# A change to a kernel

A Trainium2 kernel in Tile for eight cores. Each change is traced through the code before it is run; then its result is given, and at the end why.

## The inputs

From the reference program:

~~~python
D_MODEL = 2048
BATCH = 1
SEQ = 512
DEPTH = 1
MIX_WIDTH = D_MODEL
DIFF_WIDTH = MIX_WIDTH // 2
MLA_WIDTH = MIX_WIDTH - DIFF_WIDTH
DH_DIFF = 64
DV_DIFF = 2 * DH_DIFF
H_DIFF = DIFF_WIDTH // DV_DIFF
QK_NOPE = 128
QK_ROPE = 64
QK_HEAD = QK_NOPE + QK_ROPE
V_MLA = 128
H_MLA = MLA_WIDTH // V_MLA
Q_LORA = 512
KV_LORA = 256
ROPE_THETA = 10000.0
D_FF = ((8 * D_MODEL + 3 * 256 - 1) // (3 * 256)) * 256
REL_BUCKETS = 32
REL_MAX_DIST = 128
Q_BLOCK = 128
EPS = 1e-6
Q_DIFF_COLS = H_DIFF * 2 * DH_DIFF
K_DIFF_COLS = H_DIFF * 2 * DH_DIFF
V_DIFF_COLS = H_DIFF * DV_DIFF
IN_COLS = Q_DIFF_COLS + K_DIFF_COLS + V_DIFF_COLS + Q_LORA + KV_LORA + QK_ROPE
kernel_name = "hybrid_diffattn_mla_adaln_encoder"
_drawn_inputs = setup_float32
def setup_float32(seed: int = 0) -> dict:
    key = jax.random.key(0)
    ks = jax.random.split(key, 24)
    f32 = jnp.float32
    L = DEPTH
    def w(k, shape, fan_in, scale=1.0):
        return jax.random.normal(k, shape, f32) * (scale * fan_in ** -0.5)
    def gain(k, shape):
        return 1.0 + 0.02 * jax.random.normal(k, shape, f32)
    return {
        "x": jax.random.normal(ks[0], (BATCH, SEQ, D_MODEL), f32),
        "c": jax.random.normal(ks[1], (BATCH, D_MODEL), f32),
        "rel_bias": 0.5 * jax.random.normal(ks[2], (REL_BUCKETS, H_DIFF), f32),
        "w_ada": w(ks[3], (L, D_MODEL, 6 * D_MODEL), D_MODEL, 0.5),
        "b_ada": 0.1 * jax.random.normal(ks[4], (L, 6 * D_MODEL), f32),
        "g_norm1": gain(ks[5], (L, D_MODEL)),
        "w_in": w(ks[6], (L, D_MODEL, IN_COLS), D_MODEL),
        "g_q_diff": gain(ks[7], (L, DH_DIFF)),
        "g_k_diff": gain(ks[8], (L, DH_DIFF)),
        "lambda_vecs": 0.1 * jax.random.normal(ks[9], (L, 4, DH_DIFF), f32),
        "g_subln": gain(ks[10], (L, DV_DIFF)),
        "g_q_a": gain(ks[11], (L, Q_LORA)),
        "w_q_b": w(ks[12], (L, Q_LORA, H_MLA * QK_HEAD), Q_LORA),
        "g_kv_a": gain(ks[13], (L, KV_LORA)),
        "w_kv_b": w(ks[14], (L, KV_LORA, H_MLA * (QK_NOPE + V_MLA)), KV_LORA),
        "g_q_mla": gain(ks[15], (L, QK_HEAD)),
        "g_k_mla": gain(ks[16], (L, QK_HEAD)),
        "w_out": w(ks[17], (L, MIX_WIDTH, D_MODEL), MIX_WIDTH),
        "g_norm2": gain(ks[18], (L, D_MODEL)),
        "w_gate": w(ks[19], (L, D_MODEL, D_FF), D_MODEL),
        "w_up": w(ks[20], (L, D_MODEL, D_FF), D_MODEL),
        "w_down": w(ks[21], (L, D_FF, D_MODEL), D_FF),
    }
def setup_float32(seed=0):
    import zlib
    import numpy as np
    out = dict(_drawn_inputs(seed))
    spreads = {}
    factors = {'rel_bias': 3.503,
     'g_norm1': 8.0,
     'g_q_diff': 8.0,
     'g_k_diff': 8.0,
     'lambda_vecs': 8.0,
     'g_subln': 24.239,
     'g_q_a': 8.0,
     'w_q_b': 3.462,
     'g_kv_a': 8.0,
     'g_q_mla': 8.0,
     'g_k_mla': 8.0,
     'g_norm2': 8.0}
    for name, (base, spread) in spreads.items():
        noise = np.random.default_rng([zlib.crc32(name.encode()), seed]).standard_normal(out[name].shape)
        drawn = base * np.exp(spread * noise) if base else spread * noise
        out[name] = __import__('jax').numpy.asarray(drawn.astype(out[name].dtype))
    for name, factor in factors.items():
        out[name] = (out[name] * factor).astype(out[name].dtype)
    return out
def setup_inputs():
    return {k: jnp.asarray(v).astype(jnp.bfloat16) for k, v in setup_float32(0).items()}
~~~

## The kernel

This version passes the check below. Parts that the changes do not touch are left out, as marked.

~~~python
import math
import numpy as np
import ml_dtypes
from concourse import mybir
import concourse.bass as bass
from concourse.expressions import smin
AF = mybir.ActivationFunctionType
ALU = mybir.AluOpType
AX = mybir.AxisListType
BF = mybir.dt.bfloat16
F32 = mybir.dt.float32
FH = mybir.dt.float16
G = [list(range(8))]
EPS = 1e-6
S, D, FF = 512, 2048, 5632
FC = FF // 8
BUCKET_STEPS = [1, 2, 3, 4, 5, 6, 7, 8, 12, 16, 23, 32, 46, 64, 91]
SYNC = mybir.DependencyInfo(mybir.DependencyClass.Sync, mybir.DependencyReason.DATA)
def input_shard_spec():
    e8 = ("core_a", "core_b", "hbm")
    return {
        "rel_bias": (None, e8),
# ... lines 23 to 31 left out
def _consts():
    bf = ml_dtypes.bfloat16
    p = np.arange(128)
    ident = np.eye(128)
    blk = (p[:, None] // 64 == p[None, :] // 64).astype(np.float64)
    ones = np.ones((128, 128))
    perm = np.zeros((128, 128))
    for m in range(64):
        perm[64 + m, m] = 1.0
        perm[64 + (m + 32) % 64, 64 + m] = 1.0
    dup = (p[:, None] % 64 == p[None, :] % 64).astype(np.float64)
    flip = np.eye(128)[::-1]
    cb = np.concatenate([ident, blk, ones, perm, dup, flip], axis=1).astype(bf)
    rel = np.arange(1024) - 511
    buck = sum((np.abs(rel) >= t).astype(np.int64) for t in BUCKET_STEPS) + np.where(rel > 0, 16, 0)
    onehot = -(np.arange(32)[:, None] == buck[None, :]).astype(np.float64)
    inv = (1.0 / (10000.0 ** (np.arange(0, 64, 2, dtype=np.float32) / np.float32(64)))).astype(np.float32)
    ang = inv[:, None] * np.arange(S, dtype=np.float32)[None, :]
    c, s = np.cos(ang), np.sin(ang)
    cs = np.concatenate([c, c, -s, s], axis=0).astype(np.float32)
    return cb, onehot.astype(bf), cs
def kernel(tc, ins, outs):
    nc = tc.nc
    out = outs[0]
    cb_np, oh_np, cs_np = _consts()
    d_cb = nc.inline_tensor(cb_np, name="k_cb")
    d_oh = nc.inline_tensor(oh_np, name="k_oh")
    d_cs = nc.inline_tensor(cs_np, name="k_cs")
    d_f = nc.dram_tensor("k_f", [1, 1024], BF)
    KB = 1024
    from contextlib import ExitStack
    es = ExitStack()
    big = es.enter_context(tc.sbuf_pool(name="big", bufs=1))
    per = es.enter_context(tc.sbuf_pool(name="per", bufs=1))
    psum = es.enter_context(tc.psum_pool(name="psum", bufs=8))
    def B(shape, dt, off, name):
        return big.tile(shape, dt, name=name, offset=off)
    def P(shape, dt, name):
        return per.tile(shape, dt, name=name)
    def PS(shape, name, dt=F32):
        return psum.tile(shape, dt, name=name, tag="b")
    lat_g = B([128, 8, 512], FH, 0, "lat_g")
    at_gd = B([128, 8, 512], BF, 8 * KB, "at_gd")
    at_gm = [B([128, 8, 256], BF, (16 + 4 * h) * KB, f"at_gm{h}") for h in range(2)]
    A0 = 80 * KB
    x_sb = B([128, 4, 2048], BF, A0, "x_sb")
    hT = B([128, 16, 512], FH, A0 + 16 * KB, "hT")
    wl = B([128, 16, 128], BF, A0 + 32 * KB, "wl")
    wq = B([128, 16, 128], BF, A0 + 36 * KB, "wq")
    wk = B([128, 16, 128], BF, A0 + 40 * KB, "wk")
    wv = B([128, 16, 128], BF, A0 + 44 * KB, "wv")
    ada_off = [A0 + 48 * KB, A0 + 56 * KB, A0 + 64 * KB, 72 * KB]
    cb = P([128, 768], BF, "cb")
    ident, blk, ones, perm, dup, flip = [cb[:, i * 128:(i + 1) * 128] for i in range(6)]
    cs = P([128, 512], F32, "cs")
    identH = P([128, 128], FH, "identH")
    identF = P([128, 128], F32, "identF")
    onesF = P([128, 128], F32, "onesF")
    colA = P([128, 32], F32, "colA")
    colB = P([128, 13], F32, "colB")
    AB = P([128, 2], F32, "AB")
    Ag = P([128, 8, 2], F32, "Ag")
    B1g = P([128, 8, 2], FH, "B1g")
    B2 = P([128, 2], F32, "B2")
    B2g = P([128, 8, 2], F32, "B2g")
    A2 = P([128, 2], F32, "A2")
    gt1 = P([128, 2], F32, "gt1")
# ... lines 99 to 103 left out
    nlam = P([128, 1], F32, "nlam")
    mega = es.enter_context(ExitStack())
    att = mega.enter_context(tc.sbuf_pool(name="att", bufs=1))
    def T(shape, dt, name, tag=None, bufs=None):
        return att.tile(shape, dt, name=name, tag=tag or name, bufs=bufs)
    rot = {}
    def RT(shape, dt, name, base, size, n):
        c = rot.get(name, 0)
        rot[name] = c + 1
        return B(shape, dt, base + size * (c % n), f"{name}_{c}")
    dma_hist = []
    depth = [4]
    def paced(out_, in_):
        d = nc.sync.dma_start(out=out_, in_=in_)
        if len(dma_hist) >= depth[0]:
            tc.add_manual_dep(d.ins, dma_hist[-depth[0]].ins.name, SYNC, reason="pace")
        dma_hist.append(d)
        return d
    def load(out_, in_):
        nc.sync.dma_start(out=out_, in_=in_)
    smalls = []
    ET = mybir.EngineType
    order = es.enter_context(ExitStack())
    order.enter_context(tc.manual_schedule(engines={ET.SP}))
    CE = {ET.PE, ET.Activation, ET.DVE}
    front = ExitStack()
    front.enter_context(tc.manual_schedule(engines=CE))
    nc.scalar.add_instruction(mybir.InstLoadActFuncSet(name=nc.get_next_instruction_name(), act_func_set_id=6, ins=[], outs=[]))
# ... lines 132 to 138 left out
        dma_hist.append(nc.sync.dma_start(out=x_sb[:, t, :], in_=ins["x"][0, t * 128:(t + 1) * 128, :]))
# ... lines 140 to 144 left out
    def load_ada(m, slot, parts=4):
        tl = B([128, 16, 256], BF, ada_off[slot], f"ada{m}")
        ada[m] = tl
        n = 16 // parts
        for h in range(parts):
            if smalls:
                load(*smalls.pop(0))
            paced(tl[:, h * n:(h + 1) * n, :],
                  mod0[h * n * 128:(h + 1) * n * 128, bass.ds(pid * 256 + m * 2048, 256)].rearrange("(t p) c -> p t c", p=128))
    def load_win(tl, base, hs=(0, 4, 8, 12)):
        for h in hs:
            if smalls:
                load(*smalls.pop(0))
            paced(tl[:, h:h + 4, :], win[h * 128:(h + 4) * 128, bass.ds(base, 128)].rearrange("(t p) c -> p t c", p=128))
    wqb = T([128, 4, 192], FH, "wqb")
    wqs = T([128, 4, 128], FH, "wqs")
    wkv = T([128, 2, 256], FH, "wkv")
# ... lines 162 to 171 left out
    def small(out_, in_):
        smalls.append((out_, in_))
# ... lines 174 to 188 left out
    nc.gpsimd.memset(onesF[:], 1.0)
    def rsqrt(dst, src, scale, post=0.0, eps=EPS):
        nc.scalar.activation(dst, src, AF.Ln, scale=scale, bias=eps)
        nc.scalar.activation(dst, dst, AF.Exp, scale=-0.5, bias=post)
    ss = T([128, 4], F32, "ss")
    rs = T([128, 4], F32, "rs")
    def sumsq(eng, t, c0, c1, dst):
        jk = B([128, c1 - c0], BF, 24 * KB + 4 * KB * t + 2 * c0, f"junk{t}_{c0}")
        src = x_sb[:, t, c0:c1]
        if eng == 0:
            nc.scalar.activation(jk[:], src, AF.Square, accum_out=dst)
        else:
            nc.vector.tensor_tensor_reduce(out=jk[:], in0=src, in1=src, scale=1.0, scalar=0.0,
                                           op0=ALU.mult, op1=ALU.add, accum_out=dst)
# ... lines 203 to 216 left out
    def trans(t):
        for h in range(2):
            pt = PS([128, 8, 128], f"pt{t}{h}", BF)
            pts[t, h] = pt
            for k in range(8):
                kk = h * 8 + k
                nc.tensor.transpose(pt[:, k, :], x_sb[:, t, kk * 128:(kk + 1) * 128], ident)
    def ev(t):
        for h in range(2):
            dst = hB[:, h * 8:(h + 1) * 8, t * 128:(t + 1) * 128]
            if h == 0:
                nc.scalar.copy(dst, pts[t, h][:])
            else:
                nc.vector.tensor_copy(dst, pts[t, h][:])
# ... lines 231 to 246 left out
    def matvec(m):
        pm = PS([128, 2], f"pm{m}")
        for j in range(2):
            for k in range(16):
                i_ = nc.tensor.matmul(pm[:, j:j + 1], ada[m][:, k, j * 128:(j + 1) * 128], cT[:, k:k + 1], start=k == 0, stop=k == 15)
                if mv_hook:
                    mv_hook[0](i_)
        return pm
    def modcol(m, dst):
        nc.vector.tensor_tensor(out=dst, in0=matvec(m)[:], in1=bcol(m), op=ALU.add)
    b1g = T([128, 2], F32, "b1g")
    def modscale(m, g, dst):
        nc.vector.scalar_tensor_tensor(out=b1g[:], in0=bcol(m), scalar=1.0, in1=g, op0=ALU.add, op1=ALU.mult)
        pm = matvec(m)
        nc.vector.tensor_tensor(out=dst, in0=pm[:], in1=g, op=ALU.mult)
        nc.vector.tensor_tensor(out=dst, in0=dst, in1=b1g[:], op=ALU.add)
# ... lines 263 to 278 left out
    load(lam_in[:], ins["lambda_vecs"].rearrange("o a b -> o (a b)").to_broadcast([128, 256]))
    paced(wkv[:].bitcast(BF), ins["w_kv_b"][0].rearrange("(t p) c -> p t c", p=128))
    wqb_ld = paced(wqb[:].bitcast(BF), ins["w_q_b"][0].rearrange("(t p) c -> p t c", p=128))
    paced(cs[:], d_cs[:, :])
    load_win(wv, pid * 128 + 2048)
    paced(xsl[:], ins["x"][0, :, bass.ds(pid * 256, 256)].rearrange("(t p) c -> p t c", p=128))
    load_ada(4, 2)
    b2b = P([128, 8, 2], FH, "b2b")
    xA = P([128, 2, 512], F32, "xA")
    gA = P([128, 2], F32, "gA")
    wmh = []
    def fw(f, k):
        if f == 10:
            return wmh[0][:, k, :]
        i = f // 2
        if i < 2:
            return wgu[f % 2, 0][:, k, i * 128:(i + 1) * 128]
        return wgu[f % 2, 1][:, k, (i - 2) * 128:(i - 1) * 128]
    pbf_ = []
    def ffn_bias(f):
        if not pbf_:
            pbf_.append(PS([128, 11], "pbf"))
        for k in range(16):
            nc.tensor.matmul(pbf_[0][:, f:f + 1], fw(f, k), b2b[:, k // 2, k % 2:k % 2 + 1], start=k == 0, stop=k == 15)
    wgu = {}
    rg = dict(replica_groups=G)
    def fill(n):
        p = PS([128, 512], "fill")
        for _ in range(n):
            nc.tensor.matmul(p[:], ident, cb[:, 0:512], start=True, stop=True)
    with tc.collective(shared_outs=[Ag[:], B1g[:], lat_g[:], at_gd[:], at_gm[0][:], at_gm[1][:], B2g[:]], sems=7, **rg) as cc:
        def gather(sem, dst, src, pat="R p f -> S p R f"):
            n = cc.remote_dma_broadcast_einops(dst, src, remote_sem=cc.sems[sem], repeat=pat)
            cc.wait_inc(cc.sems[sem], n, acquire=[dst])
        gather(0, Ag[:], AB[:, 0:2])
        prs_ = PS([128, 512], "prs")
        def rs_row(t):
            dr = T([128, 128], FH, "dr", bufs=4)
            nc.vector.tensor_scalar(out=dr[:], in0=ident, scalar1=rs[:, t:t + 1], scalar2=None, op0=ALU.mult)
            drs.append(dr)
        drs = []
        B1 = T([128, 2], FH, "B1")
        for k in range(16):
            if k in (8, 12):
                rs_row((k - 8) // 2)
                rs_row((k - 8) // 2 + 1)
            nc.vector.tensor_scalar(out=hT[:, k, :], in0=hB[:, k, :], scalar1=Ag[:, k // 2, k % 2:k % 2 + 1], scalar2=None, op0=ALU.mult)
        def proj(w, p, k0, k1):
            for k in range(k0, k1):
                nc.tensor.matmul(p[:], w[:, k, :], hT[:, k, :], start=k == 0, stop=k == 15)
# ... lines 329 to 339 left out
        bsb = T([128, 4], F32, "bsb")
        def unscale(p, name):
            t_ = T([128, 512], F32, "un_" + name, tag="un", bufs=2)
            nc.vector.tensor_tensor(out=t_[:], in0=p[:], in1=rsb[:], op=ALU.mult)
            return t_
        def bias(w, i):
            pb_ = PS([128, 1], f"pb{i}")
            for k in range(16):
                nc.tensor.matmul(pb_[:], w[:, k, :], B1g[:, k // 2, k % 2:k % 2 + 1], start=k == 0, stop=k == 15)
            nc.vector.tensor_copy(bsb[:, i:i + 1], pb_[:])
            return bsb[:, i:i + 1]
        def rstd_act(p, n):
            r = RT([128, 512], F32, "rbc", A0, 2 * KB, 3)
            rsqrt(r[:], p[:], 1.0 / n, eps=epsb[:])
            return r
        def square(p, b, name):
            sq = T([128, 512], BF, "sq_" + name, tag="sq", bufs=3)
            nc.scalar.activation(sq[:], p[:], AF.Square, bias=b)
            return sq
        def stat(sq, m):
            pst = PS([128, 512], "pst")
            nc.tensor.matmul(pst[:], m, sq[:], start=True, stop=True)
            return pst
# ... lines 363 to 366 left out
        lat = T([128, 512], FH, "lat")
# ... lines 368 to 373 left out
        def lam():
            for n in range(2):
                lj = T([128, 64], F32, "lj", bufs=2)
                nc.vector.tensor_tensor_reduce(out=lj[:], in0=lam_in[:, n * 128:n * 128 + 64], in1=lam_in[:, n * 128 + 64:n * 128 + 128],
                                               scale=1.0, scalar=0.0, op0=ALU.mult, op1=ALU.add, accum_out=ls[:, n:n + 1])
            nc.scalar.activation(ls[:], ls[:], AF.Exp)
        def lam2():
            nc.vector.tensor_tensor(out=nlam[:], in0=ls[:, 1:2], in1=ls[:, 0:1], op=ALU.subtract)
            nc.vector.tensor_scalar(out=nlam[:], in0=nlam[:], scalar1=0.2, scalar2=None, op0=ALU.subtract)
        pb = PS([128, 13], "pb", BF)
        nc.tensor.transpose(pb[:], rowsB[:], ident[0:13, 0:13])
        cpe = T([128, 2], BF, "cpe")
        cdf = T([128, 2], BF, "cdf")
        nc.scalar.copy(colB[:], pb[:])
        nc.scalar.copy(cpe[:], pb[:, 7:10:2])
        nc.scalar.copy(cdf[:], pb[:, 10:12])
        pe2 = PS([128, 4], "pe2")
        nc.tensor.matmul(pe2[:, 0:2], perm, cpe[:], start=True, stop=True)
        nc.tensor.matmul(pe2[:, 2:4], dup, cdf[:], start=True, stop=True)
        nc.vector.tensor_copy(colB[:, 7:10:2], pe2[:, 0:2])
        nc.vector.tensor_copy(colB[:, 10:12], pe2[:, 2:4])
        gqk, csub = T([128, 1], F32, "gqk"), T([128, 1], F32, "csub")
        nc.vector.tensor_tensor(out=gqk[:], in0=colB[:, 10:11], in1=colB[:, 11:12], op=ALU.mult)
        nc.vector.tensor_scalar(out=gqk[:], in0=gqk[:], scalar1=-0.125, scalar2=None, op0=ALU.mult)
        nc.vector.tensor_scalar(out=csub[:], in0=colB[:, 12:13], scalar1=0.8, scalar2=None, op0=ALU.mult)
        nc.vector.tensor_scalar(out=colB[:, 6:8], in0=colB[:, 6:8], scalar1=2.0 ** -6, scalar2=None, op0=ALU.mult)
        rk_ = rstd_act(stat(sqk_, blk), 64)
        kT = T([128, 512], FH, "kT")
        nc.vector.scalar_tensor_tensor(out=kT[:], in0=tk[:], scalar=bk, in1=rk_[:], op0=ALU.add, op1=ALU.mult)
        nc.vector.tensor_scalar(out=kT[:], in0=kT[:], scalar1=gqk[:], scalar2=None, op0=ALU.mult)
        proj(wq, pq, 6, 14)
        tb = T([128, 896], BF, "tb")
        for h in range(2):
            pf = PS([128, 448], f"pg{h}")
            nc.tensor.matmul(pf[:], flip, tfl[:, h * 448:(h + 1) * 448], start=True, stop=True)
            nc.scalar.copy(tb[:, h * 448:(h + 1) * 448], pf[:])
        proj(wq, pq, 14, 16)
        load_ada(2, 0)
        load_ada(3, 1)
# ... lines 413 to 422 left out
        sqv = B([128, 2, 512], BF, A0 + 10 * KB, "sqv")
        sqc = B([128, 4, 512], BF, A0 + 6 * KB, "sqc")
        kn = B([128, 512], FH, A0 + 34 * KB, "kn")
        kr = B([128, 512], FH, A0 + 35 * KB, "kr")
        qn = B([128, 512], FH, A0 + 32 * KB, "qn")
        qp = B([128, 512], FH, A0 + 33 * KB, "qp")
        knT = B([128, 512], FH, A0 + 72 * KB, "knT")
        kpT = B([128, 512], FH, A0 + 73 * KB, "kpT")
        vm = B([128, 4, 128], BF, A0 + 75 * KB, "vm")
        sqn = B([128, 512], BF, A0 + 12 * KB, "sqn")
        sqp = B([64, 512], BF, A0 + 13 * KB, "sqp")
        sqk = B([128, 512], BF, A0 + 14 * KB, "sqk")
        sqkp = B([64, 512], BF, A0 + 15 * KB, "sqkp")
        qT = T([128, 512], FH, "qT")
        vd = T([128, 4, 128], BF, "vd")
        u1 = T([128, 4], F32, "u1")
        rq = T([128, 4], F32, "rq")
        rvp = T([128, 4], F32, "rvp")
        def probs():
            c = rot.get("pr", 0)
            rot["pr"] = c + 1
            c %= 9
            return B([128, 512], BF, A0 + (36 + c) * KB if c < 5 else (68 + c - 5) * KB, f"pr{rot['pr']}")
        dst_ = {}
        def dlog(i):
            sm = T([128, 2], F32, "smd", bufs=3)
            pls, prs = [], []
            for c in range(2):
                pl_ = PS([128, 512], "plg")
                r0 = c * 64
                nc.tensor.matmul(pl_[:], qT[r0:r0 + 64, i * 128:(i + 1) * 128], kT[r0:r0 + 64, :], start=True, stop=True)
                pls.append(pl_)
            for c in range(2):
                nm = T([128, 1], F32, "nm", bufs=4)
                o0 = 384 - 128 * i
                nc.vector.tensor_tensor_reduce(out=pls[c][:], in0=pls[c][:], in1=tb[:, o0:o0 + 512], scale=1.0, scalar=3.0e38,
                                               op0=ALU.add, op1=ALU.min, accum_out=nm[:])
                pr = probs()
                nc.scalar.activation(pr[:], pls[c][:], AF.Exp, scale=-1.0, bias=nm[:], accum_out=sm[:, c:c + 1])
                prs.append(pr)
            dst_[i] = (prs, sm)
        def ddiag(i):
            prs, sm = dst_[i]
            rc = T([128, 2], F32, "rcd", bufs=3)
            nc.vector.reciprocal(rc[:], sm[:])
            dgs = [T([128, 128], BF, "dg", bufs=10) for _ in range(2)]
            nc.vector.tensor_scalar(out=dgs[0][:], in0=ident, scalar1=rc[:, 0:1], scalar2=None, op0=ALU.mult)
            nc.vector.tensor_scalar(out=dgs[1][:], in0=ident, scalar1=rc[:, 1:2], scalar2=nlam[:], op0=ALU.mult, op1=ALU.mult)
            dst_[i] = list(zip(prs, dgs))
        def att_t(i, parts, po, v, eng):
            n_ = rot.get("aT", 0)
            rot["aT"] = n_ + 1
            if n_ % 4 < 3:
                aT = B([128, 4, 128], BF, A0 + (41 + n_ % 4) * KB, f"aT{n_}")
            else:
                aT = T([128, 4, 128], BF, "aTx")
            pT = PS([128, 4, 128], "pT")
            c0 = i * 128 % po.shape[-1]
            for kt in range(4):
                for n, (pr, dg) in enumerate(parts):
                    nc.tensor.matmul(pT[:, kt, :], pr[:, kt * 128:(kt + 1) * 128], dg[:],
                                     start=n == 0, stop=n == len(parts) - 1)
            if eng:
                nc.scalar.copy(aT[:], pT[:])
            else:
                nc.vector.tensor_copy(aT[:], pT[:])
            def pv_():
                for kt in range(4):
                    nc.tensor.matmul(po[:, c0:c0 + 128], v[:, kt, :], aT[:, kt, :], start=kt == 0, stop=kt == 3)
            return pv_
        sm_ = {}
        def mlog(i, wait=False):
            sl = slice(i * 128, (i + 1) * 128)
            pl_ = PS([128, 512], "plg")
            nc.tensor.matmul(pl_[:], qn[:, sl], knT[:], start=True, stop=False)
            nc.tensor.matmul(pl_[:], qp[:, sl], kpT[:], start=False, stop=True)
            nm = T([128, 1], F32, "nm", bufs=4)
            nc.vector.tensor_reduce(out=nm[:], in_=pl_[:], axis=AX.X, op=ALU.max, negate=True)
            nc.vector.tensor_tensor(out=nm[:], in0=nm[:], in1=rq[:, i:i + 1], op=ALU.mult)
            def ex():
                pr = probs()
                sm = T([128, 1], F32, "smm", bufs=4)
                nc.scalar.activation(pr[:], pl_[:], AF.Exp, scale=rq[:, i:i + 1], bias=nm[:], accum_out=sm[:])
                sm_[i] = (pr, sm)
            return ex if wait else ex()
        def mdiag(i):
            pr, sm = sm_[i]
            rc = T([128, 1], F32, "rcm", bufs=2)
            nc.vector.reciprocal(rc[:], sm[:])
            dg = T([128, 128], BF, "dg", bufs=10)
            nc.vector.tensor_scalar(out=dg[:], in0=ident, scalar1=rc[:], scalar2=None, op0=ALU.mult)
            sm_[i] = [(pr, dg)]
        nc.gpsimd.tensor_tensor(out=sqc[:], in0=lat_g[:, 0:4, :], in1=lat_g[:, 0:4, :], op=ALU.mult)
        nc.gpsimd.tensor_tensor(out=sqc[:, 0:2, :], in0=sqc[:, 0:2, :], in1=sqc[:, 2:4, :], op=ALU.add)
        nc.gpsimd.tensor_tensor(out=sqc[:, 0, :], in0=sqc[:, 0, :], in1=sqc[:, 1, :], op=ALU.add)
        nc.vector.tensor_tensor(out=sqv[:], in0=lat_g[:, 4:6, :], in1=lat_g[:, 4:6, :], op=ALU.mult)
        bq = bias(wq, 2)
        fill(3)
        tq = unscale(pq, "q")
        sqq_ = square(tq, bq, "q")
        lam()
        pst2 = PS([128, 512], "pst")
        for k in range(2):
            nc.tensor.matmul(pst2[:], ones, sqv[:, k, :], start=k == 0, stop=k == 1)
        pkp = PS([128, 512], "pkp")
        nc.tensor.matmul(pkp[:], perm, lat_g[:, 6, :], start=True, stop=True)
        for k in range(2):
            nc.vector.tensor_scalar(out=wkv[:, k, :], in0=wkv[:, k, :].bitcast(BF), scalar1=colB[:, 4 + k:5 + k], scalar2=None, op0=ALU.mult)
        fill(1)
        psq = stat(sqq_, blk)
        pzk = PS([128, 512], "pzk")
        for k in range(2):
            nc.tensor.matmul(pzk[:], wkv[:, k, 0:128], lat_g[:, 4 + k, :], start=k == 0, stop=k == 1)
        rq_ = rstd_act(psq, 64)
        for k in range(4):
            nc.vector.tensor_scalar(out=wqb[:, k, :], in0=wqb[:, k, :].bitcast(BF), scalar1=colB[:, k:k + 1], scalar2=None, op0=ALU.mult)
        nc.vector.tensor_copy(wqs[:, :, 0:64], wqb[:, :, 128:192])
        nc.vector.tensor_copy(wqs[:, :, 64:96], wqb[:, :, 160:192])
        nc.vector.tensor_copy(wqs[:, :, 96:128], wqb[:, :, 128:160])
        lam2()
        nc.vector.scalar_tensor_tensor(out=kr[:], in0=pkp[:], scalar=colB[:, 9:10], in1=cs[:], op0=ALU.mult, op1=ALU.mult)
        r1 = rstd_act(pst2, 256)
        pz = [PS([128, 512], "pzn"), PS([128, 512], "pzp")]
        for k in range(4):
            nc.tensor.matmul(pz[0][:], wqb[:, k, 0:128], lat_g[:, k, :], start=k == 0, stop=k == 3)
        nc.vector.scalar_tensor_tensor(out=qT[:], in0=tq[:], scalar=bq, in1=rq_[:], op0=ALU.add, op1=ALU.mult)
        nc.scalar.activation(sqkp[:], pkp[0:64, :], AF.Square)
        nc.vector.tensor_tensor(out=kn[:], in0=pzk[:], in1=r1[:], op=ALU.mult)
        nc.vector.tensor_tensor(out=sqk[:], in0=kn[:], in1=kn[:], op=ALU.mult)
        dlog(0)
        for k in range(4):
            nc.tensor.matmul(pz[1][:], wqs[:, k, :], lat_g[:, k, :], start=k == 0, stop=k == 3)
        pst3 = PS([128, 512], "pst")
        nc.tensor.matmul(pst3[:], ones, sqk[:], start=True, stop=False)
        nc.tensor.matmul(pst3[:], ones[0:64, :], sqkp[:], start=False, stop=True)
        nc.scalar.activation(sqn[:], pz[0][:], AF.Square)
        nc.scalar.mul(qn[:], pz[0][:], colB[:, 6:7])
        dlog(1)
        rk = rstd_act(pst3, 192)
        nc.vector.scalar_tensor_tensor(out=qp[:], in0=pz[1][:], scalar=colB[:, 7:8], in1=cs[:], op0=ALU.mult, op1=ALU.mult)
        nc.scalar.activation(sqp[:], pz[1][0:64, :], AF.Square)
        ddiag(0)
        pkd = PS([128, 512], "pkd")
        nc.tensor.matmul(pkd[:], dup, kr[:], start=True, stop=True)
        pv = PS([128, 512], "pv")
        dlog(2)
        proj(wv, pv, 0, 4)
        nc.vector.scalar_tensor_tensor(out=knT[:], in0=kn[:], scalar=colB[:, 8:9], in1=rk[:], op0=ALU.mult, op1=ALU.mult)
        nc.vector.tensor_tensor(out=kpT[:], in0=pkd[:], in1=rk[:], op=ALU.mult)
        dlog(3)
        ddiag(1)
        proj(wv, pv, 4, 8)
        pss = PS([128, 3, 4], "pss")
        o1 = ones[:, 0:1]
        for i in range(4):
            sl = slice(i * 128, (i + 1) * 128)
            nc.tensor.matmul(pss[:, 0, i:i + 1], sqn[:, sl], o1, start=True, stop=False)
            nc.tensor.matmul(pss[:, 0, i:i + 1], sqp[:, sl], ones[0:64, 0:1], start=False, stop=True)
            nc.tensor.matmul(pss[:, 1, i:i + 1], sqc[:, 0, sl], o1, start=True, stop=True)
            for k in range(2):
                nc.tensor.matmul(pss[:, 2, i:i + 1], sqv[:, k, sl], o1, start=k == 0, stop=k == 1)
        nc.vector.tensor_scalar(out=u1[:], in0=pss[:, 1, :], scalar1=192.0 * EPS / 512.0, scalar2=192.0 * EPS * EPS, op0=ALU.mult, op1=ALU.add)
        nc.vector.tensor_tensor(out=u1[:], in0=pss[:, 0, :], in1=u1[:], op=ALU.add)
        nc.scalar.activation(rq[:], u1[:], AF.Ln, scale=2.0 ** -12)
        nc.scalar.activation(rq[:], rq[:], AF.Exp, scale=-0.5)
        rsqrt(rvp[:], pss[:, 2, :], 1.0 / 256, eps=epsb[:])
        mlog(0)
        ddiag(2)
        po = PS([128, 512], "po")
        pv0 = att_t(0, dst_[0], po, vd, 0)
        proj(wv, pv, 8, 12)
        mlog(1)
        pv1 = att_t(1, dst_[1], po, vd, 1)
        proj(wv, pv, 12, 16)
        bv = bias(wv, 3)
        vT = T([128, 512], BF, "vT", tag="lat", bufs=1)
        tv = unscale(pv, "v")
        nc.scalar.activation(vT[:], tv[:], AF.Identity, bias=bv)
        ddiag(3)
        mdiag(0)
        pv2 = att_t(2, dst_[2], po, vd, 0)
        modcol(3, B2[:])
        gather(4, B2g[:], B2[:])
        modscale(4, colA[:, 30:32], A2[:])
        px = []
        for j in range(2):
            px.append(PS([128, 4, 128], f"px{j}", BF))
            for t in range(4):
                nc.tensor.transpose(px[j][:, t, :], xsl[:, t, j * 128:(j + 1) * 128], ident)
        pvt = PS([128, 4, 128], "pvt", BF)
        for i in range(4):
            nc.tensor.transpose(pvt[:, i, :], vT[:, i * 128:(i + 1) * 128], ident)
        nc.scalar.copy(vd[:], pvt[:])
        pv3 = att_t(3, dst_[3], po, vd, 0)
        mdiag(1)
        pv0()
        pv1()
        pv2()
        pv3()
        sqo = square(po, 0.0, "o")
        ex2 = mlog(2, True)
        pso = stat(sqo, ones)
        ro = rstd_act(pso, 128)
        ex2()
        pvm = PS([128, 4, 128], "pvm")
        for i in range(4):
            for k in range(2):
                nc.tensor.matmul(pvm[:, i, :], lat_g[:, 4 + k, i * 128:(i + 1) * 128], wkv[:, k, 128:256], start=k == 0, stop=k == 1)
        for i in range(4):
            nc.vector.tensor_scalar(out=vm[:, i, :], in0=pvm[:, i, :], scalar1=rvp[:, i:i + 1], scalar2=None, op0=ALU.mult)
        od = T([128, 512], BF, "od", tag="lat", bufs=1)
        nc.vector.scalar_tensor_tensor(out=od[:], in0=po[:], scalar=csub[:], in1=ro[:], op0=ALU.mult, op1=ALU.mult)
        gather(2, at_gd[:], od[:])
        nc.vector.tensor_copy(b2b[:], B2g[:])
        mlog(3)
        pom = [PS([128, 256], f"pom{h}") for h in range(2)]
        om = B([128, 512], BF, A0 + 74 * KB, "om")
        pv0 = att_t(0, sm_[0], pom[0], vm, 1)
        pv1 = att_t(1, sm_[1], pom[0], vm, 0)
        fill(3)
        pm2 = matvec(2)
        ffn_bias(0)
        mdiag(2)
        pv2 = att_t(2, sm_[2], pom[1], vm, 0)
        pv0()
        pv1()
        nc.scalar.copy(om[:, 0:256], pom[0][:])
        gather(3, at_gm[0][:], om[:, 0:256])
        fill(2)
        mdiag(3)
        pv3 = att_t(3, sm_[3], pom[1], vm, 0)
        pv2()
        fill(1)
        pv3()
        fill(1)
        nc.scalar.copy(om[:, 256:512], pom[1][:])
        gather(6, at_gm[1][:], om[:, 256:512])
        nc.vector.tensor_tensor(out=gt1[:], in0=pm2[:], in1=bcol(2), op=ALU.add)
        nc.vector.tensor_tensor(out=gA[:], in0=gt1[:], in1=A2[:], op=ALU.mult)
        for j in range(2):
            nc.scalar.copy(xTs[:, j, :], px[j][:].rearrange("p a b -> p (a b)"))
            nc.vector.tensor_scalar(out=xA[:, j, :], in0=px[j][:].rearrange("p a b -> p (a b)"), scalar1=A2[:, j:j + 1], scalar2=None, op0=ALU.mult)
        pw = [[PS([128, 256], f"pw{j}{sh}") for sh in range(2)] for j in range(2)]
        def wout(j, sh, half):
            for h in range(8):
                src = at_gm[sh][:, h, :] if half else at_gd[:, h, sh * 256:(sh + 1) * 256]
                nc.tensor.matmul(pw[j][sh][:], wo[:, 8 * half + h, j * 128:(j + 1) * 128], src, start=half == 0 and h == 0, stop=half == 1 and h == 7)
        for j, sh, half in ((0, 0, 0), (1, 0, 0), (0, 1, 0), (0, 0, 1), (1, 0, 1), (1, 1, 0), (0, 1, 1), (1, 1, 1)):
            wout(j, sh, half)
    dgf = [P([128, 128], F32, f"dgf{j}") for j in range(2)]
    def gt2_col():
        modcol(5, gt2[:])
        for j in range(2):
            nc.vector.tensor_scalar(out=dgf[j][:], in0=identF[:], scalar1=gt2[:, j:j + 1], scalar2=None, op0=ALU.mult)
    def gt2_bc():
        pgb = PS([128, 256], "pgb")
        for j in range(2):
            nc.tensor.matmul(pgb[:, j * 128:(j + 1) * 128], onesF[:], dgf[j][:], start=True, stop=True)
        nc.scalar.copy(gbc[:], pgb[:])
    mega.close()
    wdp = es.enter_context(tc.sbuf_pool(name="wdp", bufs=1, reuse_waits="tile"))
    wd = wdp.tile([128, 8, 5, 256], BF, name="wd")
    wdm = wdp.tile([128, 8, 256], BF, name="wdm")
# ... lines 686 to 690 left out
    FO = dict(gt=(0, 2, 2), sil=(4, 2, 2), R2=(8, 2, 1), ut=(10, 2, 2), actl=(14, 1, 5), u=(0, 0.5, 4),
              st=(4, 1, 1), actm=(72, 1, 1), xr=(19, 4, 1), o1=(77, 1, 2), ob=(79, 0.5, 2))
    def F(shape, dt, name, tag=None, bufs=None):
        o, n, b = FO[tag or name]
        return RT(shape, dt, tag or name, int(o * KB), int(n * KB), b)
    with tc.collective(shared_outs=[t[:] for t in act_g + [actm_g] + u_g + out_g + [st_g]], sems=15, **rg) as cc:
        def gather(sem, dst, src, pat="R p f -> S p R f"):
            n = cc.remote_dma_broadcast_einops(dst, src, remote_sem=cc.sems[sem], repeat=pat)
            cc.wait_inc(cc.sems[sem], n, acquire=[dst])
# ... lines 700 to 715 left out
        def make_r2():
            p = PS([128, 512], "pr2")
            nc.tensor.matmul(p[:], ones[0:8, :], st_g[:], start=True, stop=True)
            rsqrt(R2[:], p[:], 1.0 / D, eps=epsb[:])
        actl = [F([128, 512], BF, f"actl{j}", tag="actl") for j in range(5)]
        actm = F([128, 256], BF, "actm")
        def mm(p, f, j):
            for r in range(8):
                nc.tensor.matmul(p[:].rearrange("p (h s) -> p h s", h=2), fw(f, 2 * r + j), u_g[j][:, :, r, :],
                                 start=(r == 0 and j == 0), stop=(r == 7 and j == 1))
        def mmh(p, f, j, h):
            for r in range(8):
                nc.tensor.matmul(p[:, h * 256:(h + 1) * 256], fw(f, 2 * r + j), u_g[j][:, h, r, :],
                                 start=(r == 0 and j == 0), stop=(r == 7 and j == 1))
        def evac(pg, pu, i):
            gt = F([128, 512], F32, "gt", bufs=2)
            sl_ = F([128, 512], F32, "sil", bufs=2)
            ut = F([128, 512], F32, "ut", bufs=2)
            nc.vector.tensor_tensor(out=gt[:], in0=pg[:], in1=R2[:], op=ALU.mult)
            nc.scalar.activation(sl_[:], gt[:], AF.Silu, bias=biasg[:, 2 * i:2 * i + 1])
            nc.vector.tensor_tensor(out=ut[:], in0=pu[:], in1=R2[:], op=ALU.mult)
            nc.vector.scalar_tensor_tensor(out=actl[i][:], in0=ut[:], scalar=biasg[:, 2 * i + 1:2 * i + 2], in1=sl_[:],
                                           op0=ALU.add, op1=ALU.mult)
            gather(3 + i, act_g[i][:], actl[i][:])
        for f in range(1, 4):
            ffn_bias(f)
        xr = F([128, 4, 256], F32, "xr")
        def xrow(t):
            px = PS([128, 256], f"pxr{t}")
            for j in range(2):
                nc.tensor.transpose(px[:, j * 128:(j + 1) * 128], x1T[:, j, t * 128:(t + 1) * 128], identF[:])
            nc.scalar.copy(xr[:, t, :], px[:])
        xrow(0)
        xrow(1)
# ... lines 750 to 753 left out
        for j in range(2):
            nc.tensor.matmul(pst[:], ones[:, 0:1], x2[j][:], start=j == 0, stop=j == 1)
        st = F([1, 512], BF, "st")
        trig = nc.vector.tensor_copy(st[:], pst[:])
        for f in range(4):
            mmh(pf_[f], f, 1, 0)
            ffn_bias((4, 6, 8, 5)[f])
        n0 = len(dma_hist)
        load_ada(5, 3)
# ... lines 763 to 767 left out
        for d in dma_hist[n0:n0 + 3]:
            tc.add_manual_dep(d.ins, trig.ins.name, SYNC, reason="pace")
        gather(2, st_g[:], st[:], "R p f -> S (R p) f")
        make_r2()
        nc.scalar.add_instruction(mybir.InstLoadActFuncSet(name=nc.get_next_instruction_name(), act_func_set_id=18, ins=[], outs=[]))
        for j in range(2):
            for f in range(4):
                mmh(pf_[f], f, j, 1)
                if j == 0:
                    if f < 3:
                        ffn_bias((7, 9, 10)[f])
                    else:
                        nc.vector.tensor_copy(biasg[:], pbf_[0][:])
                elif f < 2:
                    xrow(2 + f)
        evac(pf_[0], pf_[1], 0)
        evac(pf_[2], pf_[3], 1)
        for i in range(2, 5):
            ps_ = [PS([128, 512], f"pf{2 * i}"), PS([128, 512], f"pf{2 * i + 1}")]
            for j in range(2):
                mm(ps_[0], 2 * i, j)
            if i == 2:
                gt2_col()
# ... lines 791 to 796 left out
        for j in range(2):
            mm(pmx, 10, j)
        gt = F([128, 512], F32, "gt", bufs=2)
        sl_ = F([128, 512], F32, "sil", bufs=2)
        nc.vector.tensor_tensor(out=gt[:], in0=pmx[:], in1=R2[:], op=ALU.mult)
        nc.scalar.activation(sl_[64:128, :], gt[0:64, :], AF.Silu, bias=biasg[0:64, 10:11])
        tiles = lambda t_: t_[64:128, :].rearrange("p (a b s) -> p b a s", a=2, b=2)
        for h in range(2):
            nc.vector.scalar_tensor_tensor(out=actm[h * 64:(h + 1) * 64, :].rearrange("p (a s) -> p a s", a=2), in0=tiles(gt)[:, h],
                                           scalar=biasg[64:128, 10:11], in1=tiles(sl_)[:, h], op0=ALU.add, op1=ALU.mult)
        gather(8, actm_g[:], actm[:])
        pd = [PS([128, 256], f"pd{t}") for t in range(4)]
        def down(t, js, first, last):
            for j in js:
                for r in range(8):
                    nc.tensor.matmul(pd[t][:], act_g[j][:, r, t * 128:(t + 1) * 128], wd[:, r, j, :],
                                     start=first and j == js[0] and r == 0, stop=last and j == js[-1] and r == 7)
        def down_mixed(a, first):
            for r in range(8):
                for h in range(2):
                    nc.tensor.matmul(pd[2 * a + h][:], actm_g[h * 64:(h + 1) * 64, r, a * 128:(a + 1) * 128], wdm[h * 64:(h + 1) * 64, r, :],
                                     start=first and r == 0, stop=False)
# ... lines 819 to 836 left out
~~~

## The check

Each version is built for the chip and then run in the instruction-level simulator with its race detector on. The run must end, and the outputs must be finite and agree with the reference within bounds. A version can fail by a data race, a semaphore race, a deadlock, NaN or inf, wrong values, a read of memory that it has not written, or a refusal by the build. The simulator fills memory that was never written with NaN and refuses most reads of bytes that still belong to an earlier tile. Tile gives a tile its slot at its first write; tiles of one tag take their slots in the order in which the code first writes them, while other ready work may be reordered; a deadlock over slots is found when the kernel is built.

## Change 1, to the kernel above

~~~diff
--- before.py
+++ after.py
@@ -63,13 +63,20 @@
     es = ExitStack()
     big = es.enter_context(tc.sbuf_pool(name="big", bufs=1))
     per = es.enter_context(tc.sbuf_pool(name="per", bufs=1))
-    psum = es.enter_context(tc.psum_pool(name="psum", bufs=8))
+    psum = es.enter_context(tc.psum_pool(name="psum", bufs=1))
     def B(shape, dt, off, name):
         return big.tile(shape, dt, name=name, offset=off)
     def P(shape, dt, name):
         return per.tile(shape, dt, name=name)
-    def PS(shape, name, dt=F32):
-        return psum.tile(shape, dt, name=name, tag="b")
+    ring, held = [0], {}
+    def PS(shape, name, dt=F32, hold=False):
+        while ring[0] in held.values():
+            ring[0] = (ring[0] + 1) % 8
+        b = ring[0]
+        ring[0] = (b + 1) % 8
+        if hold:
+            held[name] = b
+        return psum.tile(shape, dt, name=name, tag=f"b{b}")
     lat_g = B([128, 8, 512], FH, 0, "lat_g")
     at_gd = B([128, 8, 512], BF, 8 * KB, "at_gd")
     at_gm = [B([128, 8, 256], BF, (16 + 4 * h) * KB, f"at_gm{h}") for h in range(2)]
@@ -297,7 +304,7 @@
     pbf_ = []
     def ffn_bias(f):
         if not pbf_:
-            pbf_.append(PS([128, 11], "pbf"))
+            pbf_.append(PS([128, 11], "pbf", hold=True))
         for k in range(16):
             nc.tensor.matmul(pbf_[0][:, f:f + 1], fw(f, k), b2b[:, k // 2, k % 2:k % 2 + 1], start=k == 0, stop=k == 15)
     wgu = {}
@@ -396,7 +403,8 @@
         nc.vector.tensor_tensor(out=gqk[:], in0=colB[:, 10:11], in1=colB[:, 11:12], op=ALU.mult)
         nc.vector.tensor_scalar(out=gqk[:], in0=gqk[:], scalar1=-0.125, scalar2=None, op0=ALU.mult)
         nc.vector.tensor_scalar(out=csub[:], in0=colB[:, 12:13], scalar1=0.8, scalar2=None, op0=ALU.mult)
-        nc.vector.tensor_scalar(out=colB[:, 6:8], in0=colB[:, 6:8], scalar1=2.0 ** -6, scalar2=None, op0=ALU.mult)
+        nc.vector.tensor_scalar(out=colB[:, 7:8], in0=colB[:, 7:8], scalar1=2.0 ** -6, scalar2=None, op0=ALU.mult)
+        nc.vector.tensor_tensor(out=colB[:, 8:9], in0=colB[:, 6:7], in1=colB[:, 8:9], op=ALU.mult)
         rk_ = rstd_act(stat(sqk_, blk), 64)
         kT = T([128, 512], FH, "kT")
         nc.vector.scalar_tensor_tensor(out=kT[:], in0=tk[:], scalar=bk, in1=rk_[:], op0=ALU.add, op1=ALU.mult)
@@ -432,7 +440,7 @@
         sqn = B([128, 512], BF, A0 + 12 * KB, "sqn")
         sqp = B([64, 512], BF, A0 + 13 * KB, "sqp")
         sqk = B([128, 512], BF, A0 + 14 * KB, "sqk")
-        sqkp = B([64, 512], BF, A0 + 15 * KB, "sqkp")
+        sqkp = B([128, 512], BF, A0 + 15 * KB, "sqkp")
         qT = T([128, 512], FH, "qT")
         vd = T([128, 4, 128], BF, "vd")
         u1 = T([128, 4], F32, "u1")
@@ -512,9 +520,8 @@
             dg = T([128, 128], BF, "dg", bufs=10)
             nc.vector.tensor_scalar(out=dg[:], in0=ident, scalar1=rc[:], scalar2=None, op0=ALU.mult)
             sm_[i] = [(pr, dg)]
+        nc.gpsimd.tensor_tensor(out=sqkp[64:128, :], in0=lat_g[64:128, 6, :], in1=lat_g[64:128, 6, :], op=ALU.mult)
         nc.gpsimd.tensor_tensor(out=sqc[:], in0=lat_g[:, 0:4, :], in1=lat_g[:, 0:4, :], op=ALU.mult)
-        nc.gpsimd.tensor_tensor(out=sqc[:, 0:2, :], in0=sqc[:, 0:2, :], in1=sqc[:, 2:4, :], op=ALU.add)
-        nc.gpsimd.tensor_tensor(out=sqc[:, 0, :], in0=sqc[:, 0, :], in1=sqc[:, 1, :], op=ALU.add)
         nc.vector.tensor_tensor(out=sqv[:], in0=lat_g[:, 4:6, :], in1=lat_g[:, 4:6, :], op=ALU.mult)
         bq = bias(wq, 2)
         fill(3)
@@ -546,7 +553,8 @@
         for k in range(4):
             nc.tensor.matmul(pz[0][:], wqb[:, k, 0:128], lat_g[:, k, :], start=k == 0, stop=k == 3)
         nc.vector.scalar_tensor_tensor(out=qT[:], in0=tq[:], scalar=bq, in1=rq_[:], op0=ALU.add, op1=ALU.mult)
-        nc.scalar.activation(sqkp[:], pkp[0:64, :], AF.Square)
+        nc.scalar.mul(qn[:], pz[0][:], 2.0 ** -6)
+        nc.gpsimd.tensor_tensor(out=sqn[:], in0=qn[:], in1=qn[:], op=ALU.mult)
         nc.vector.tensor_tensor(out=kn[:], in0=pzk[:], in1=r1[:], op=ALU.mult)
         nc.vector.tensor_tensor(out=sqk[:], in0=kn[:], in1=kn[:], op=ALU.mult)
         dlog(0)
@@ -554,107 +562,109 @@
             nc.tensor.matmul(pz[1][:], wqs[:, k, :], lat_g[:, k, :], start=k == 0, stop=k == 3)
         pst3 = PS([128, 512], "pst")
         nc.tensor.matmul(pst3[:], ones, sqk[:], start=True, stop=False)
-        nc.tensor.matmul(pst3[:], ones[0:64, :], sqkp[:], start=False, stop=True)
-        nc.scalar.activation(sqn[:], pz[0][:], AF.Square)
-        nc.scalar.mul(qn[:], pz[0][:], colB[:, 6:7])
+        nc.tensor.matmul(pst3[:], ones[64:128, :], sqkp[64:128, :], start=False, stop=True)
         dlog(1)
         rk = rstd_act(pst3, 192)
         nc.vector.scalar_tensor_tensor(out=qp[:], in0=pz[1][:], scalar=colB[:, 7:8], in1=cs[:], op0=ALU.mult, op1=ALU.mult)
-        nc.scalar.activation(sqp[:], pz[1][0:64, :], AF.Square)
+        nc.scalar.activation(sqp[:], pz[1][0:64, :], AF.Square, scale=2.0 ** -6)
         ddiag(0)
         pkd = PS([128, 512], "pkd")
         nc.tensor.matmul(pkd[:], dup, kr[:], start=True, stop=True)
-        pv = PS([128, 512], "pv")
+        pv = PS([128, 4, 128], "pv", hold=True)
+        def vch(i):
+            for k in range(16):
+                nc.tensor.matmul(pv[:, i, :], hT[:, k, i * 128:(i + 1) * 128], wv[:, k, :], start=k == 0, stop=k == 15)
+        def vev(i):
+            nc.vector.tensor_scalar(out=vd[:, i, :], in0=pv[:, i, :], scalar1=rs[:, i:i + 1], scalar2=None, op0=ALU.mult)
+        vch(0)
         dlog(2)
-        proj(wv, pv, 0, 4)
+        vch(1)
         nc.vector.scalar_tensor_tensor(out=knT[:], in0=kn[:], scalar=colB[:, 8:9], in1=rk[:], op0=ALU.mult, op1=ALU.mult)
         nc.vector.tensor_tensor(out=kpT[:], in0=pkd[:], in1=rk[:], op=ALU.mult)
         dlog(3)
         ddiag(1)
-        proj(wv, pv, 4, 8)
-        pss = PS([128, 3, 4], "pss")
+        vch(2)
+        pss = PS([128, 4, 4], "pss")
         o1 = ones[:, 0:1]
         for i in range(4):
             sl = slice(i * 128, (i + 1) * 128)
             nc.tensor.matmul(pss[:, 0, i:i + 1], sqn[:, sl], o1, start=True, stop=False)
             nc.tensor.matmul(pss[:, 0, i:i + 1], sqp[:, sl], ones[0:64, 0:1], start=False, stop=True)
-            nc.tensor.matmul(pss[:, 1, i:i + 1], sqc[:, 0, sl], o1, start=True, stop=True)
+            for k in range(4):
+                nc.tensor.matmul(pss[:, 1, i:i + 1], sqc[:, k, sl], o1, start=k == 0, stop=k == 3)
             for k in range(2):
                 nc.tensor.matmul(pss[:, 2, i:i + 1], sqv[:, k, sl], o1, start=k == 0, stop=k == 1)
-        nc.vector.tensor_scalar(out=u1[:], in0=pss[:, 1, :], scalar1=192.0 * EPS / 512.0, scalar2=192.0 * EPS * EPS, op0=ALU.mult, op1=ALU.add)
+        for k in range(16):
+            nc.tensor.matmul(pss[:, 3, 0:1], wv[:, k, :], B1g[:, k // 2, k % 2:k % 2 + 1], start=k == 0, stop=k == 15)
+        nc.vector.tensor_scalar(out=u1[:], in0=pss[:, 1, :], scalar1=192.0 * EPS / 512.0 / 4096.0, scalar2=192.0 * EPS * EPS / 4096.0, op0=ALU.mult, op1=ALU.add)
         nc.vector.tensor_tensor(out=u1[:], in0=pss[:, 0, :], in1=u1[:], op=ALU.add)
-        nc.scalar.activation(rq[:], u1[:], AF.Ln, scale=2.0 ** -12)
+        nc.scalar.activation(rq[:], u1[:], AF.Ln)
         nc.scalar.activation(rq[:], rq[:], AF.Exp, scale=-0.5)
         rsqrt(rvp[:], pss[:, 2, :], 1.0 / 256, eps=epsb[:])
+        nc.vector.tensor_scalar(out=bsb[:, 2:3], in0=nlam[:], scalar1=1.0, scalar2=None, op0=ALU.add)
+        nc.vector.tensor_tensor(out=bsb[:, 3:4], in0=pss[:, 3, 0:1], in1=bsb[:, 2:3], op=ALU.mult)
+        bv = bsb[:, 3:4]
         mlog(0)
         ddiag(2)
-        po = PS([128, 512], "po")
+        vev(0)
+        vev(1)
+        po = PS([128, 512], "po", hold=True)
         pv0 = att_t(0, dst_[0], po, vd, 0)
-        proj(wv, pv, 8, 12)
+        vch(3)
         mlog(1)
+        vev(2)
         pv1 = att_t(1, dst_[1], po, vd, 1)
-        proj(wv, pv, 12, 16)
-        bv = bias(wv, 3)
-        vT = T([128, 512], BF, "vT", tag="lat", bufs=1)
-        tv = unscale(pv, "v")
-        nc.scalar.activation(vT[:], tv[:], AF.Identity, bias=bv)
+        vev(3)
+        held.pop("pv")
         ddiag(3)
         mdiag(0)
         pv2 = att_t(2, dst_[2], po, vd, 0)
+        mlog(2)
+        pv0()
+        pv3 = att_t(3, dst_[3], po, vd, 1)
+        mdiag(1)
+        pv1()
+        pv2()
+        pv3()
+        sqo = square(po, bv, "o")
+        pvm = PS([128, 4, 128], "pvm")
+        for i in range(4):
+            for k in range(2):
+                nc.tensor.matmul(pvm[:, i, :], lat_g[:, 4 + k, i * 128:(i + 1) * 128], wkv[:, k, 128:256], start=k == 0, stop=k == 1)
+        pso = stat(sqo, ones)
+        ro = rstd_act(pso, 128)
+        mlog(3)
+        for i in range(4):
+            nc.vector.tensor_scalar(out=vm[:, i, :], in0=pvm[:, i, :], scalar1=rvp[:, i:i + 1], scalar2=None, op0=ALU.mult)
+        od = T([128, 512], BF, "od", tag="lat", bufs=1)
+        odt = T([128, 512], F32, "odt", tag="un", bufs=2)
+        nc.vector.tensor_scalar(out=odt[:], in0=po[:], scalar1=bv, scalar2=csub[:], op0=ALU.add, op1=ALU.mult)
+        held.pop("po")
+        pom = [PS([128, 256], f"pom{h}") for h in range(2)]
+        om = B([128, 512], BF, A0 + 74 * KB, "om")
+        pv0 = att_t(0, sm_[0], pom[0], vm, 0)
+        nc.vector.tensor_tensor(out=od[:], in0=odt[:], in1=ro[:], op=ALU.mult)
+        gather(2, at_gd[:], od[:])
+        pv1 = att_t(1, sm_[1], pom[0], vm, 1)
         modcol(3, B2[:])
         gather(4, B2g[:], B2[:])
+        mdiag(2)
+        pv0()
+        pv1()
+        nc.scalar.copy(om[:, 0:256], pom[0][:])
+        gather(3, at_gm[0][:], om[:, 0:256])
+        pv2 = att_t(2, sm_[2], pom[1], vm, 0)
+        mdiag(3)
+        pv3 = att_t(3, sm_[3], pom[1], vm, 0)
         modscale(4, colA[:, 30:32], A2[:])
+        pv2()
+        pv3()
         px = []
         for j in range(2):
             px.append(PS([128, 4, 128], f"px{j}", BF))
             for t in range(4):
                 nc.tensor.transpose(px[j][:, t, :], xsl[:, t, j * 128:(j + 1) * 128], ident)
-        pvt = PS([128, 4, 128], "pvt", BF)
-        for i in range(4):
-            nc.tensor.transpose(pvt[:, i, :], vT[:, i * 128:(i + 1) * 128], ident)
-        nc.scalar.copy(vd[:], pvt[:])
-        pv3 = att_t(3, dst_[3], po, vd, 0)
-        mdiag(1)
-        pv0()
-        pv1()
-        pv2()
-        pv3()
-        sqo = square(po, 0.0, "o")
-        ex2 = mlog(2, True)
-        pso = stat(sqo, ones)
-        ro = rstd_act(pso, 128)
-        ex2()
-        pvm = PS([128, 4, 128], "pvm")
-        for i in range(4):
-            for k in range(2):
-                nc.tensor.matmul(pvm[:, i, :], lat_g[:, 4 + k, i * 128:(i + 1) * 128], wkv[:, k, 128:256], start=k == 0, stop=k == 1)
-        for i in range(4):
-            nc.vector.tensor_scalar(out=vm[:, i, :], in0=pvm[:, i, :], scalar1=rvp[:, i:i + 1], scalar2=None, op0=ALU.mult)
-        od = T([128, 512], BF, "od", tag="lat", bufs=1)
-        nc.vector.scalar_tensor_tensor(out=od[:], in0=po[:], scalar=csub[:], in1=ro[:], op0=ALU.mult, op1=ALU.mult)
-        gather(2, at_gd[:], od[:])
-        nc.vector.tensor_copy(b2b[:], B2g[:])
-        mlog(3)
-        pom = [PS([128, 256], f"pom{h}") for h in range(2)]
-        om = B([128, 512], BF, A0 + 74 * KB, "om")
-        pv0 = att_t(0, sm_[0], pom[0], vm, 1)
-        pv1 = att_t(1, sm_[1], pom[0], vm, 0)
-        fill(3)
         pm2 = matvec(2)
-        ffn_bias(0)
-        mdiag(2)
-        pv2 = att_t(2, sm_[2], pom[1], vm, 0)
-        pv0()
-        pv1()
-        nc.scalar.copy(om[:, 0:256], pom[0][:])
-        gather(3, at_gm[0][:], om[:, 0:256])
-        fill(2)
-        mdiag(3)
-        pv3 = att_t(3, sm_[3], pom[1], vm, 0)
-        pv2()
-        fill(1)
-        pv3()
-        fill(1)
         nc.scalar.copy(om[:, 256:512], pom[1][:])
         gather(6, at_gm[1][:], om[:, 256:512])
         nc.vector.tensor_tensor(out=gt1[:], in0=pm2[:], in1=bcol(2), op=ALU.add)
@@ -662,6 +672,7 @@
         for j in range(2):
             nc.scalar.copy(xTs[:, j, :], px[j][:].rearrange("p a b -> p (a b)"))
             nc.vector.tensor_scalar(out=xA[:, j, :], in0=px[j][:].rearrange("p a b -> p (a b)"), scalar1=A2[:, j:j + 1], scalar2=None, op0=ALU.mult)
+        nc.vector.tensor_copy(b2b[:], B2g[:])
         pw = [[PS([128, 256], f"pw{j}{sh}") for sh in range(2)] for j in range(2)]
         def wout(j, sh, half):
             for h in range(8):
@@ -737,7 +748,7 @@
             nc.vector.scalar_tensor_tensor(out=actl[i][:], in0=ut[:], scalar=biasg[:, 2 * i + 1:2 * i + 2], in1=sl_[:],
                                            op0=ALU.add, op1=ALU.mult)
             gather(3 + i, act_g[i][:], actl[i][:])
-        for f in range(1, 4):
+        for f in range(4):
             ffn_bias(f)
         xr = F([128, 4, 256], F32, "xr")
         def xrow(t):
@@ -778,6 +789,7 @@
                         ffn_bias((7, 9, 10)[f])
                     else:
                         nc.vector.tensor_copy(biasg[:], pbf_[0][:])
+                        held.pop("pbf")
                 elif f < 2:
                     xrow(2 + f)
         evac(pf_[0], pf_[1], 0)
~~~

### Trace

1. The hunks in order:
- PSUM pool: one tag `b` with 8 slots becomes tags `b0`..`b7` with one slot each. `PS` walks a ring and skips banks in `held`.
- `ffn_bias`: `pbf` is held.
- `colB`: only column 7 takes 2^-6; column 8 becomes col 6 × col 8.
- `sqkp`: 128 partitions, written by GpSimd at 64:128 from `lat_g[64:128, 6]`; the two `sqc` folds go.
- `qn` scaled by 2^-6, `sqn` by GpSimd from `qn`, `sqp` with scale 2^-6.
- Value path: `pv` [128, 4, 128] held, `vch`/`vev` fill `vd`; `vT`, `tv`, `pvt` go; `pss` gains row 3; `bsb` columns 2 and 3 rewritten.
- Attention tail reordered; `odt` added on tag `un`; fills removed; `b2b` copy moved; `ffn_bias(0)` moved to the second phase; three `held.pop`.

2. Ring, first stretch. Call `pst2` index 0, bank 0; no hold exists yet. Then `pkp` 1, `fill` 2, `psq` 3, `pzk` 4, `pzn` 5, `pzp` 6, dlog(0) on 7 and 0, `pst3` 1, dlog(1) on 2 and 3, `pkd` 4, `pv` 5 (held). Does a tile return to a bank before its predecessor's last read is issued? Bank 0: `r1` reads `pst2` before dlog(0). Bank 1: `kr` is now the only reader of `pkp`, before `pst3`. Bank 4: `kn` reads `pzk` before `pkd`. Bank 5: `qn` reads `pzn` before `pv`. All readers come earlier.

3. Ring, middle. dlog(2) takes 6 and 7 (`qp` and `sqp` have read `pzp`; the first `plg` has been exponentiated). dlog(3) takes 0 and 1 (`rk` has read `pst3`). `pss` 2, mlog(0) 3, `po` 4 held (`kpT` has read `pkd`). The ring skips 5: pT0 6, mlog(1) 7, pT1 0. `held.pop("pv")` follows `vev(3)`. pT2 1, mlog(2) 2 (`u1`, `rvp` and `bsb` col 3 have read `pss`), pT3 3, skip 4, `pvm` 5, `pso` 6, mlog(3) 7. `po` is popped after `odt`, its last reader.

4. Ring, tail. `pom0` 0, `pom1` 1, pT 2, pT 3, pm3 4, pT 5 (`vm` read `pvm`), pT 6 (`ro` read `pso`), pm4 7, `px0` 0, `px1` 1. Bank 0: `nc.scalar.copy(om[:, 0:256], pom[0][:])` is issued before `px0`. Bank 1: `nc.scalar.copy(om[:, 256:512], pom[1][:])` stands after the `px` loop and after `pm2 = matvec(2)`.

5. Is that a cycle? The first `px1` transpose on PE waits for the release of `pom1`, thus for that ScalarE copy. The copy needs pv2() and pv3(), which stand before `px` on PE, and their `aT` copies, both on VectorE (`eng` 0). ScalarE's preceding instruction in the tail is the copy of `pom[0]`, which needs pv0() and pv1(). Neither reads `px`; the ScalarE copies of `px` to `xTs` come later. So ScalarE reaches the copy while PE waits, the bank frees, and PE goes on. Taking the manual schedule as an order per engine, this is a stall without a cycle.

6. Ring, rest. `pm2` 2, `pw` 3, 4, 5, 6. If the unseen lines before `ffn_bias` allocate nothing, `pbf` is 7, held; pxr0 0, pxr1 1. Suppose the unseen lines take four `pf_` and `pst` on 2..6. Then `pr2` skips 7 to 0, xrow(2) 1, and xrow(3) lands on 2, perhaps `pf_[0]`, whose read in `evac` comes later in the text. The read is VectorE's `gt` multiply, needing `pf_[0]`, complete at j=1, f=0, and `R2`, and nothing in xrow(3); its VectorE predecessors wait on nothing in xrow(3) either. The Silu behind xrow(3)'s copy on ScalarE is not needed to free the bank. No cycle either. Afterwards `pf4`..`pf9`, pm5, `pgb`, `pmx` and `pd` return to banks already evacuated.

7. `pq` is allocated in unseen lines. From the printed lines after it: `pb`, `pe2`, `pst`, pg0, pg1, pb2, `fill`, then `unscale(pq, "q")`. That is seven allocations, so the eighth, `pst2`, follows the read. One more unseen allocation would put `fill` on its bank; VectorE has already copied pb2, so PE would only wait for `unscale`. Two more would put pb2 on it, and the `bsb` copy before `unscale` would then close a cycle. The unseen lines are not guessed at; this stays a residual risk.

8. Value projection. `vch(i)` puts tokens on partitions: `pv[p, i, :]` is token i·128+p, and `rs[:, i:i + 1]` is that token's scale, as `rs_row` uses it. Four groups share the bank, but each runs k = 0..15 to its end before the next begins. The Trainium skill's PSUM page says `first_mm` clears written bits, not data; finished columns survive. `vev(0)` beside `vch(3)`: Tile serializes two engines on one bank. The same holds for `pss` row 3, issued after its other groups end.

9. Bias. Weights per query sum to 1 + `nlam`, because `dgs[1]` carries `nlam`. `bsb[:, 3:4]` is the wv bias times `nlam + 1`, one value per value channel; `po` has channels on partitions. `square(po, bv, "o")` and `odt` both add it before the norm and product. Does the write to `bsb[:, 2:3]` destroy `bq`? `sqq_` and `qT` are issued earlier, and the dependency is tracked.

10. Scales. `perm[64 + m, m] = 1` makes `pkp[0:64]` equal `lat_g[64:128, 6]`, so GpSimd's square is the same data, and `ones[64:128, :]` matches its start partition. Only 64:128 of `sqkp` is written and only that is read; its 1 KiB ends at A0+16 KiB, where `hT` begins. Query squares now carry 2^-12, both `u1` constants are divided by 4096, and Ln's 2^-12 is dropped: consistent. Column 6's gain moves to `knT` through column 8; about 64 times a normalized value fits fp16. `colB[:, 7:10:2]` is filled before both edits.

11. `sqc` unfolded: four products are summed by `start=k == 0, stop=k == 3`, the same total. GpSimd touches only SBUF (`qn`, `lat_g`), as it must, since it has no PSUM port. `qn` at A0+32 KiB lies over `wl`, whose projection is earlier.

12. Slots in SBUF. Probability slots: mlog(1) takes 0 and mlog(2) takes 1 after att_t(0); mlog(3) takes 2 after att_t(1). `aT` n=4..6 and `aTx` n=7 follow pv0()..pv3() of the first half. `dg` number 11 follows the first one's use. `odt` uses `un` in place of `tv`; `od` uses `lat` alone. `vd` is filled by `vev(0..3)` before pv0().

13. Gathers keep semaphores 2, 4, 3, 6, one increment source each, with only the issue order changed, the same on all cores. `b2b` is copied from `B2g` before the first `ffn_bias`, now in the second phase, and `pbf` is copied to `biasg` before its pop.

14. Weighing: no certain fault appears. The riskiest new access is `px1` on `pom1`'s bank, closed by the ScalarE copy that depends on nothing behind it. Unseen allocations around `pq` leave some chance of a slot deadlock. The forecast is a pass.

Verdict before the run: it passes the check (chance of passing: 78 in 100).

### Result

The version passed the check.

## Why change 1 passed

A near version deadlocked:

~~~text
concourse.bass_interp.DeadlockException: Deadlock detected!
Tile pr2_1606 (needed by I-1607, InstMatmult from kernel.py::729) is waiting for a slot of tag 'b3' of pool 'psum' (bufs=1); all of that tag's slots are held by pbf_1378.
If the tiles on a line above must be live at the same time, raise bufs= for their tag or give some of them another tag.
Core 0, ins I-1608, InstActivation from kernel.py::198 deadlocked waiting for instruction I-1607, InstMatmult from kernel.py::729 to complete in instruction I-1608
Core 0, ins I-1609, InstActivation from kernel.py::199 deadlocked waiting for instruction I-1608, InstActivation from kernel.py::198 to complete in instruction I-1609
[cut]
~~~

From that version to this one:

~~~diff
--- before.py
+++ after.py
@@ -305,5 +305,5 @@
     def ffn_bias(f):
         if not pbf_:
-            pbf_.append(PS([128, 11], "pbf"))
+            pbf_.append(PS([128, 11], "pbf", hold=True))
         for k in range(16):
             nc.tensor.matmul(pbf_[0][:, f:f + 1], fw(f, k), b2b[:, k // 2, k % 2:k % 2 + 1], start=k == 0, stop=k == 15)
@@ -790,4 +790,5 @@
                     else:
                         nc.vector.tensor_copy(biasg[:], pbf_[0][:])
+                        held.pop("pbf")
                 elif f < 2:
                     xrow(2 + f)
~~~

With one slot per tag, a PSUM tile waits until the earlier tile on its bank has been released, which needs that tile's last access. The place most easily broken is `pbf`: it is allocated at the first `ffn_bias` call and stays live until `nc.vector.tensor_copy(biasg[:], pbf_[0][:])`, while the ring goes on handing out banks. `PS([128, 11], "pbf", hold=True)` makes `while ring[0] in held.values()` skip its bank, and `held.pop("pbf")` frees it only after that copy is issued.

The near version lacked both lines. Its message says `pr2_1606` waits for tag `b3`, "all of that tag's slots are held by pbf_1378". In the code `make_r2()` is called before the loop holding the last `ffn_bias((7, 9, 10)[f])` calls and the copy. The likely cycle is that the `pr2` matmul stands ahead of those matmuls on TensorE and so blocks the accesses that must finish before `pbf` is released; the printed part of the message names the held slot, the waiting matmul and the two activations behind it, not the rest of the cycle.

The rule comes from the code (`bufs=1`, eight tags) and the message. `pv` and `po` outlive later allocations too, and are held and popped after `vev(3)` and after `odt`.

On a chip. No chip run of this version is shown, and a pass in the simulator leaves that open.

The trace in hindsight. Step 6 decided it: it places `pbf` in the ring and has `pr2` skip its bank. It does not spell out that `pr2` precedes the remaining `ffn_bias` calls, the deadlock that the hold prevents.

Its bank numbers are counted from `pst2` as 0 and rest on suppositions about left-out lines, so the tag `b3` in the near version's message does not contradict its 7 for `pbf`. The two versions differ only in the hold and the pop, so `pbf` is on `b3` here too. That `pr2` fell on `pbf`'s bank without the hold agrees with the seven tiles that step 6 supposes between them.

Step 7 rests on left-out allocations around `pq`; the pass settles that doubt, and the possible wait in step 5, for the built schedule. Step 12 says "`od` uses `lat` alone"; the printed code also has `lat = T([128, 512], FH, "lat")`, whose tag defaults to `lat`, so the tag is shared, though with `vT` gone. Step 13's "one increment source each" holds only in the sense of one gather call per semaphore: in such a broadcast every core adds to every receiver's semaphore.

To carry over. When a rotating PSUM pool becomes one slot per tag picked round-robin, list every tile that stays live while other tiles are allocated, and check that its bank is skipped from allocation until its last access has been issued, or that its remaining accesses depend on nothing behind the first write of the next tile on that bank.
